# A change to a kernel

A Trainium2 kernel in Tile. Each change is traced through the code before it is run; then its result is given, and at the end why.

## The inputs

From the reference program:

~~~python
D_MODEL = 1024
BATCH = 1
SEQ = 512
DEPTH = 2
RW_HEADS = 8
RW_HEAD_DIM = 64
RW_WIDTH = RW_HEADS * RW_HEAD_DIM
RW_DECAY_LORA = 64
RW_ICLR_LORA = 64
RW_GATE_LORA = 128
RW_COLS = 3 * RW_WIDTH + RW_DECAY_LORA + RW_ICLR_LORA + RW_GATE_LORA
RW_GN_EPS = 64e-5
DA_HEADS = 4
DA_HEAD_DIM = 64
DA_WIDTH = DA_HEADS * 2 * DA_HEAD_DIM
DA_COLS = 3 * DA_WIDTH
DA_BLOCK = 128
GD_HEADS = 4
GD_HEAD_DIM = 128
GD_WIDTH = GD_HEADS * GD_HEAD_DIM
GD_CONV = 4
GD_CHUNK = 64
GD_COLS = 3 * GD_WIDTH + 2 * GD_HEADS + GD_WIDTH
N_BRANCH = 3
BRANCH_WIDTH = 512
GATE_COLS = N_BRANCH * D_MODEL
IN_COLS = RW_COLS + DA_COLS + GD_COLS + GATE_COLS
D_FF = 2816
ALPHA = (2.0 * DEPTH) ** 0.25
BETA = (8.0 * DEPTH) ** -0.25
kernel_name = "hybrid_rwkv7_diffattn_gdn_macaron_deepnorm"
F32 = jnp.float32
~~~

The reference program's inputs, by name, type and shape:

~~~text
x: float32 [1, 512, 1024]
ffn1_w_in: float32 [2, 1024, 5632]
ffn1_w_out: float32 [2, 2816, 1024]
ln1_g: float32 [2, 1024]
ln1_b: float32 [2, 1024]
mix_w_in: float32 [2, 1024, 8456]
rw_shift_mu: float32 [2, 1792]
rw_w0: float32 [2, 512]
rw_w_up: float32 [2, 64, 512]
rw_a0: float32 [2, 512]
rw_a_up: float32 [2, 64, 512]
rw_g_up: float32 [2, 128, 512]
rw_k_k: float32 [2, 512]
rw_k_a: float32 [2, 512]
rw_r_k: float32 [2, 8, 64]
rw_ln_g: float32 [2, 512]
rw_ln_b: float32 [2, 512]
da_lam_q1: float32 [2, 64]
da_lam_k1: float32 [2, 64]
da_lam_q2: float32 [2, 64]
da_lam_k2: float32 [2, 64]
da_norm_g: float32 [2, 128]
gd_conv_w: float32 [2, 4, 1536]
gd_a_log: float32 [2, 4]
gd_dt_bias: float32 [2, 4]
gd_norm_g: float32 [2, 128]
mix_w_branch: float32 [2, 3, 512, 1024]
mix_w_out: float32 [2, 1024, 1024]
ln2_g: float32 [2, 1024]
ln2_b: float32 [2, 1024]
ffn2_w_in: float32 [2, 1024, 5632]
ffn2_w_out: float32 [2, 2816, 1024]
ln3_g: float32 [2, 1024]
ln3_b: float32 [2, 1024]
~~~

## The kernel

This version passes the check below. Parts that the changes do not touch are left out, as marked.

~~~python
import math
from collections import deque
from contextlib import ExitStack
import concourse.bass as bass
import concourse.tile as tile
from concourse import mybir
from concourse._compat import with_exitstack
F32 = mybir.dt.float32
F32R = mybir.dt.float32r
I32 = mybir.dt.int32
ACTF = mybir.ActivationFunctionType
ALU = mybir.AluOpType
AX = mybir.AxisListType
D = 1024
T = 512
NT = T // 128
# ... lines 17 to 32 left out
for _c in "RDRDRRDGGDGG":
    _n = "RDG".index(_c)
    ORDER.append((_n, sum(n == _n for n, _ in ORDER)))
UNIT_COLS = [lambda h: [128 * c for c in (h, 4 + h, 8 + h)],
             lambda h: [DA0 + 128 * c for c in (h, 4 + h, 8 + h)],
             lambda h: [GD0 + 128 * c for c in (4 + h, h, 8 + h)] + [GD0 + 1544 + 128 * h]]
EWF = 3
AB = 1
# ... lines 41 to 47 stand in the diff
T2B = 53
WRB = 4
WPB = 3
class Queue:
    def __init__(self, eng, cost, est):
        self.eng, self.cost, self.est, self.t = eng, cost, est, 0.0
        self.last, self.inorder = None, False
    def __getattr__(self, op):
# ... lines 56 to 67 left out
class Estimate:
# ... lines 69 to 94 left out
    def c_act(self, op, n, k):
        return 80 + n / 1.2 + (94 if any(hasattr(k.get(x), "tensor") for x in ("scale", "bias")) else 0)
# ... lines 97 to 113 left out
class Net:
    def __init__(self, ctx, tc, a):
# ... lines 116 to 127 left out
        self.ps = pool("ps", 8 - PJB, space=bass.MemoryType.PSUM)
        self.consts()
    def t2(self, shape=(128, 512), dt=F32, name="t2"):
        return self.t2p.tile(list(shape), dt, tag="t2", name=name)
    def psum(self, shape=(128, 512), name="ps"):
        return self.ps.tile(list(shape), F32, tag="ps", name=name)
    def sm(self, n, name, bufs=None):
        return self.smp.tile([128, n], F32, tag=name, name=name, bufs=bufs)
    def m128(self, name):
        return self.smp.tile([128, 128], F32, tag="m", name=name, bufs=12)
    def mm(self, out, lhsT, rhs, **kw):
        return self.nc.tensor.matmul(out, lhsT, rhs, **kw)
    def tr(self, out, in_, ident):
        return self.nc.tensor.transpose(out, in_, ident)
    def consts(self):
        nc, c = self.nc, self.const
        P = 128
        self.ones = c.tile([P, P], F32, name="ones")
        nc.gpsimd.memset(self.ones, 1.0)
        self.ident = c.tile([P, P], F32, name="ident")
        nc.gpsimd.affine_select(out=self.ident, in_=self.ones, pattern=[[-1, P]], compare_op=ALU.is_equal,
# ... lines 149 to 151 left out
    def more_consts(self):
        nc, c = self.nc, self.const
        P = 128
        def tri(name, sign, base):
            m = c.tile([P, P], F32, name=name)
            nc.gpsimd.affine_select(out=m, in_=self.ones, pattern=[[-sign, P]], compare_op=ALU.is_ge,
                                    fill=0.0, base=base, channel_multiplier=sign)
            return m
        self.m_gt = tri("m_gt", 1, -1)
        self.m_le = tri("m_le", -1, 0)
        self.r_gt, self.r_le = (c.tile([P, P], F32R, name=n) for n in ("r_gt", "r_le"))
        nc.gpsimd.tensor_copy(out=self.r_gt, in_=self.m_gt)
        nc.gpsimd.tensor_copy(out=self.r_le, in_=self.m_le)
        self.r_id = c.tile([P, P], F32R, name="r_id")
        nc.gpsimd.tensor_copy(out=self.r_id, in_=self.ident)
        self.neg = c.tile([P, 2, 2, P], F32R, name="neg")
        for i, m in enumerate((self.m_gt, self.m_le)):
# ... lines 169 to 180 stand in the diff
            for j in range(3):
                nc.gpsimd.affine_select(out=self.m3[r, j, :], in_=self.ones[r, 0:64], pattern=[[1, 64]],
                                        compare_op=ALU.is_ge, fill=0.0, base=-1 if j == 0 else 0, channel_multiplier=-1)
        self.bd = c.tile([P, P], F32, name="bd")
        nc.gpsimd.memset(self.bd, 0.0)
        nc.gpsimd.memset(self.bd[0:64, 0:64], 1.0)
        nc.gpsimd.memset(self.bd[64:128, 64:128], 1.0)
        self.r_bd = c.tile([P, P], F32R, name="r_bd")
        nc.gpsimd.tensor_copy(out=self.r_bd, in_=self.bd)
        b, nb = 16, P // 32
        self.lev = c.tile([P, P], F32, name="lev")
        nc.gpsimd.memset(self.lev, 0.0)
        v = self.lev.rearrange("p (n h b) -> p n h b", h=2, b=b)[:, :, 0, :]
        nc.gpsimd.memset(v, 1.0)
        nc.gpsimd.affine_select(out=v, in_=v, pattern=[[-2 * b, nb], [0, b]], compare_op=ALU.is_ge,
# ... lines 196 to 210 stand in the diff
        nc.gpsimd.affine_select(out=self.ndist, in_=self.ndist, pattern=[[-1, 512]], compare_op=ALU.is_ge,
                                fill=-1e30, base=384, channel_multiplier=1)
        self.mhalf = c.tile([P, 16], F32, name="mhalf")
        nc.gpsimd.memset(self.mhalf, -0.5)
    def bc(self, m, n):
        return m[:, None, :].to_broadcast([128, n, m.shape[-1]])
    def rsqrt(self, out, in_, scale, eps, n):
        nc = self.nc
        nc.vector.tensor_scalar(out=out, in0=in_, scalar1=scale, scalar2=eps, op0=ALU.mult, op1=ALU.add)
# ... lines 220 to 232 left out
    def ahead(self, n, split=True):
        while self.plan and self.plan[0] is not None and len(self.ready) + len(self.raw) < n + LOADED:
            self.raw.append(self.load(*self.plan.popleft()))
        while split and self.raw and len(self.ready) < n:
            self.ready.append(self.parts(*self.raw.popleft()))
    def load(self, src, nk):
        raw = self.wrp.tile([128, 1024], F32, tag="wr", name="wr")[:, 0:nk * src.shape[1]]
        self.nc.sync.dma_start(out=raw.rearrange("p (k c) -> p k c", k=nk), in_=src.rearrange("(k p) c -> p k c", p=128))
        return raw, nk
    def parts(self, raw, nk, early=False):
        nc = self.nc
        n = raw.shape[-1]
        if n == 32 * KD:
            raw = raw.rearrange("p (k c) -> p k c", k=nk)[:, :, 0:8]
            w = self.wp.tile([128, 1024], F32R, tag="wh", name="wab")[:, 0:16 * KD].rearrange("p (k c) -> p k c", k=nk)
            nc.scalar.copy(out=w[:, :, 0:8], in_=raw)
            nc.vector.tensor_tensor(out=w[:, :, 8:16], in0=raw, in1=w[:, :, 0:8].bitcast(F32), op=ALU.subtract)
            return [w[:, k, :] for k in range(nk)]
        if early:
            hi, lo = ([self.t2(dt=F32R, name="we") for _ in range(2)] for _ in range(2))
# ... lines 253 to 255 left out
        for i, (h, l) in enumerate(zip(hi, lo)):
            nc.scalar.copy(out=h, in_=raw[:, m * i:m * i + m])
            nc.vector.tensor_tensor(out=l, in0=raw[:, m * i:m * i + m], in1=h.bitcast(F32), op=ALU.subtract)
        return [[t.rearrange("p (k c) -> p k c", c=n // nk)[:, k, :] for t in ts for k in range(nk // len(ts))]
                for ts in (hi, lo)]
    def plan_col(self, wd, c0):
        (self.plan if self.nearly >= EARLY else self.first).append((wd[:, c0:c0 + 128], 8))
        self.nearly += 1
    def plan_out(self, wd, k0, n):
        for half in range(2):
            for kp in range(0, n, 2):
                self.plan.append((wd[(k0 + kp) * 128:(k0 + kp + 2) * 128, 512 * half:512 * half + 512], 2))
    def plan_ffn(self, w_in, w_out):
        self.nearly = 0
        for g0, g1 in GROUPS:
# ... lines 271 to 275 left out
            else:
                self.plan.append(None)
    def plan_mix(self, wm, wb, wo):
        self.nearly = 0
        for c0 in [128 * 12, 128 * 13]:
            self.plan_col(wm, c0)
        for i, (n, h) in enumerate(ORDER):
            if i == AB:
                self.plan.append((wm[:, GD0 + 1536:GD0 + 1568], 8))
# ... lines 285 to 300 left out
        self.mm(out, lh[0], rh[0], start=first, stop=False)
        self.mm(out, lh[0], rh[1], start=False, stop=False)
        self.mm(out, lh[1], rh[0], start=False, stop=last)
    def split(self, src, name, n=512):
# ... lines 305 to 307 left out
        nc.scalar.copy(out=hi, in_=src)
# ... lines 309 to 311 left out
    def halves(self, src, out, scale=1.0):
# ... lines 313 to 340 left out
    def ln(self, xt, lnp, short):
        nc = self.nc
        st = self.sm(12, "lnst")
# ... lines 344 to 347 left out
        rs = self.sm(2, "lnrs")
# ... lines 349 to 389 left out
    def early_proj(self, half):
        s = slice(256 * half, 256 * half + 256)
        for i, wc in enumerate(self.ew):
            if half == 0:
                self.early.append(self.ps.tile([128, 512], F32, tag="pj", name="pe", bufs=PJB))
# ... lines 395 to 400 left out
        for tt in (2, 3):
# ... lines 402 to 423 left out
    def out_acc(self, lhs, scale, acc):
        n = len(lhs)
        for half in range(2):
            ps = [self.psum(name="oa") for _ in range(NT)]
# ... lines 428 to 442 left out
    def out_last(self, lhs, scale, acc, g, b, out=None):
# ... lines 444 to 452 left out
        for tt in range(NT):
# ... lines 454 to 470 left out
    def seven_lhs(self, t, odd):
        TT = self.nc.vector.tensor_tensor
# ... lines 473 to 477 left out
        TT(out=r1[:, a], in0=t[:, b], in1=odd[:, b], op=ALU.add)
        TT(out=r1[:, b], in0=r1[:, a], in1=t[:, a], op=ALU.subtract)
        x3 = self.split(r1, "sa")
        TT(out=r2[:, a], in0=t[:, a], in1=t[:, b], op=ALU.subtract)
        TT(out=r2[:, b], in0=odd[:, a], in1=r1[:, b], op=ALU.subtract)
# ... lines 483 to 490 left out
    def seven_rhs(self, B):
        TT = self.nc.vector.tensor_tensor
# ... lines 493 to 522 left out
        bank = lambda tag, n: [self.ps.tile([128, 512], F32, tag=tag, name="oa", bufs=n) for _ in range(2)]
# ... lines 524 to 553 left out
    def ffn(self, w_out, g, b, out=None):
        nc = self.nc
        acc = [[None, None] for _ in range(NT)]
        for g0, g1 in GROUPS:
            hs = []
            seven = g1 <= SEVEN
            for j in range(g0, g1):
# ... lines 561 to 579 left out
                if seven and j == g0:
                    B = [self.seven_load(w_out, g0)]
# ... lines 582 to 591 left out
    def load_x(self, x):
# ... lines 593 to 604 left out
        for tt in (2, 3):
            load(tt)
            raw.append(self.load(*self.first.popleft()))
        p = self.psum(name="warm")
        for _ in range(5):
            self.mm(p[:, 0:128], self.ident, self.ident, start=True, stop=True)
        for tt in range(2):
# ... lines 612 to 616 left out
    def params(self, l):
        nc, a = self.nc, self.a
        rows = self.m128("rows")
# ... lines 620 to 637 left out
        pt = self.prm.tile([128, 128], F32, tag="pt", name="pt")
        nc.vector.tensor_copy(out=pt, in_=p)
        P = {k: (lambda c0: (lambda j=0: pt[:, c0 + j:c0 + j + 1]))(c) for k, c in col.items()}
# ... lines 641 to 643 left out
        def derive(name, src, cnt, s1, s2):
            nonlocal n
            c = col[src]
            nc.vector.tensor_scalar(out=dv[:, n:n + cnt], in0=pt[:, c:c + cnt], scalar1=s1, scalar2=s2,
                                    op0=ALU.mult, op1=ALU.add)
            P[name] = (lambda c0: (lambda j=0: dv[:, c0 + j:c0 + j + 1]))(n)
# ... lines 650 to 658 left out
        self.P = P
# ... lines 660 to 666 left out
        nc.scalar.copy(out=self.gup[0], in_=gup)
        nc.vector.tensor_tensor(out=self.gup[1], in0=gup, in1=self.gup[0].bitcast(F32), op=ALU.subtract)
        lq = self.t2((128, 4, 64), name="lq")
        for j, nm in enumerate(("lam_q1", "lam_q2", "lam_k1", "lam_k2")):
            nc.sync.dma_start(out=lq[:, j, :], in_=a["da_" + nm][l][None, :].to_broadcast([128, 64]))
        nc.vector.tensor_tensor(out=lq[:, 0:2, :], in0=lq[:, 0:2, :], in1=lq[:, 2:4, :], op=ALU.mult)
        ls = self.prm.tile([128, 3], F32, tag="ls", name="ls")
        nc.vector.tensor_reduce(out=ls[:, 0:2], in_=lq[:, 0:2, :], axis=AX.X, op=ALU.add)
        nc.scalar.activation(out=ls[:, 0:2], in_=ls[:, 0:2], func=ACTF.Exp)
        nc.vector.tensor_scalar(out=ls[:, 2:3], in0=ls[:, 1:2], scalar1=self.lam_init, scalar2=None, op0=ALU.subtract)
        nc.vector.tensor_tensor(out=ls[:, 2:3], in0=ls[:, 2:3], in1=ls[:, 0:1], op=ALU.subtract)
        self.nlam = ls[:, 2:3]
        self.dtb = self.prm.tile([128, 4], F32, tag="dtb", name="dtb")
        self.nea = self.prm.tile([128, 4], F32, tag="nea", name="nea")
        nc.sync.dma_start(out=self.dtb, in_=a["gd_dt_bias"][l][None, :].to_broadcast([128, 4]))
# ... lines 682 to 767 stand in the diff
        nc = self.nc
        t = self.t2(name="sh")
        nc.scalar.activation(out=t, in_=p, func=ACTF.Identity, scale=self.P["omu"](j))
        nc.vector.scalar_tensor_tensor(out=t[:, 1:T], in0=p[:, 0:T - 1], scalar=self.P["mu"](j), in1=t[:, 1:T],
                                       op0=ALU.mult, op1=ALU.add)
        return t
    def rw_col(self, j):
        return self.shift((yield from self.proj()), j)
    def rw_lora(self):
        nc = self.nc
        t = yield from self.rw_col(12)
        nc.scalar.activation(out=t[0:64, :], in_=t[0:64, :], func=ACTF.Tanh)
        self.wdad = self.twice(t, "wdad")
        t = yield from self.rw_col(13)
        nc.scalar.activation(out=t, in_=t, func=ACTF.Tanh, scale=0.5)
        nc.vector.tensor_scalar(out=t, in0=t, scalar1=0.5, scalar2=0.5, op0=ALU.mult, op1=ALU.add)
        self.gd = self.split(t, "gd")
    def tok4(self, src, name):
        p = self.psum(name="tk")
        for tt in range(NT):
            self.tr(p[:, 128 * tt:128 * tt + 128], src[:, 128 * tt:128 * tt + 128], self.ident)
        t = self.t2((128, 4, 128), name=name)
        self.nc.scalar.copy(out=t.rearrange("p a b -> p (a b)"), in_=p)
        return t
    def rw_pair(self, j, r, k, v):
        nc, P, t2 = self.nc, self.P, self.t2
        TT = nc.vector.tensor_tensor
        STT = nc.vector.scalar_tensor_tensor
        cw = -math.exp(-0.5) / 2
        cs = slice(128 * j, 128 * j + 128)
# ... lines 798 to 800 left out
        quad = lambda name: [t2((128, 2, 2, 128), name=name) for _ in range(2)]
        pw = self.psum(name="pw")
        self.mm64(pw, self.lora, self.wdad, 0, cs, slice(0, T))
        lw = t2(name="lw")
        nc.scalar.activation(out=lw, in_=pw, func=ACTF.Tanh, scale=0.5, bias=P["hw0"](j))
        nc.vector.tensor_scalar(out=lw, in0=lw, scalar1=cw, scalar2=cw, op0=ALU.mult, op1=ALU.add)
        AR = quad("AR")
        for h in range(2):
            nc.scalar.activation(out=AR[h][:, :, 0, :], in_=hv(k, h), func=ACTF.Identity, scale=P["k_k"](j))
        p = self.psum((128, 4, 128), "pkk")
        for tt in range(NT):
            self.tr(p[:, tt, :], AR[tt // 2][:, tt % 2, 0, :], self.ident)
        sq = t2(name="sq")
        nc.scalar.activation(out=sq, in_=p.rearrange("p t c -> p (t c)"), func=ACTF.Square)
        G = t2(name="G")
        for c in range(8):
            s = slice(64 * c, 64 * c + 64)
            nc.vector.tensor_tensor_scan(out=G[:, s], data0=self.ones[:, 0:64], data1=lw[:, s],
                                         initial=0.0, op0=ALU.mult, op1=ALU.add)
        VU, KB = ([t2((128, 4, 128), name=n) for _ in range(2)] for n in ("VU", "KB"))
        p = self.psum((128, 4, 128), "pv2")
        for tt in range(NT):
            self.tr(p[:, tt, :], v[:, 128 * tt:128 * tt + 128], self.ident)
        for q in range(2):
            qs = slice(64 * q, 64 * q + 64)
            nc.scalar.copy(out=VU[q][qs], in_=p[qs])
        yield
        pa = self.psum(name="pa")
        self.mm64(pa, self.lora, self.wdad, 1, cs, slice(0, T))
        ta = t2(name="ta")
        nc.scalar.activation(out=ta, in_=pa, func=ACTF.Tanh, scale=0.5, bias=P["ha0"](j))
        E = lw
        nc.scalar.activation(out=E, in_=G, func=ACTF.Exp)
        nc.scalar.activation(out=G, in_=G, func=ACTF.Exp, scale=-1.0)
        Ef = self.sm(8, "Ef", bufs=4)
        nc.gpsimd.tensor_copy(out=Ef, in_=c8(E)[:, :, 63])
        n2 = self.sm(8, "n2", bufs=4)
        nn2 = self.sm(8, "nn2", bufs=4)
        nc.vector.tensor_reduce(out=n2, in_=c8(sq), axis=AX.X, op=ALU.add)
        nc.vector.tensor_scalar(out=n2, in0=n2, scalar1=1e-6, scalar2=None, op0=ALU.add)
        nc.vector.reciprocal(out=n2, in_=n2)
        nc.vector.tensor_scalar(out=nn2, in0=n2, scalar1=-1.0, scalar2=None, op0=ALU.mult)
        be = t2(name="be")
        for h in range(2):
            STT(out=hv(be, h), in0=hv(ta, h), scalar=1.0, in1=AR[h][:, :, 0, :], op0=ALU.add, op1=ALU.mult)
        STT(out=be, in0=be, scalar=0.5, in1=G, op0=ALU.mult, op1=ALU.mult)
        nc.scalar.activation(out=ta, in_=ta, func=ACTF.Identity, scale=P["hka"](j), bias=P["oka"](j))
        TT(out=k, in0=k, in1=ta, op=ALU.mult)
        STT(out=sq, in0=r, scalar=P["r_k"](j), in1=k, op0=ALU.mult, op1=ALU.mult)
        kap = k
        nc.gpsimd.tensor_tensor(out=kap, in0=k, in1=G, op=ALU.mult)
        for h in range(2):
            TT(out=c4(AR[h][:, :, 0, :])[:, :, :, 1:64], in0=c4(AR[h][:, :, 0, :])[:, :, :, 1:64],
               in1=c4(hv(E, h))[:, :, :, 0:63], op=ALU.mult)
            nc.gpsimd.tensor_tensor(out=AR[h][:, :, 1, :], in0=hv(r, h), in1=hv(E, h), op=ALU.mult)
        yield
        pb = self.psum(name="pb")
        for i, t in enumerate(self.split(sq, "sq")):
# ... lines 859 to 876 stand in the diff
        for tt in range(NT):
            self.tr(p[:, tt, :], kap[:, 128 * tt:128 * tt + 128], self.ident)
        for q in range(2):
            qs = slice(64 * q, 64 * q + 64)
            nc.scalar.copy(out=KB[q][qs], in_=p[qs])
        p = self.psum((128, 4, 128), "pb")
        for tt in range(1, NT):
            self.tr(p[:, tt, :], be[:, 128 * tt - 64:128 * tt + 64], self.ident)
# ... lines 885 to 891 stand in the diff
            for tp in range(2):
                for q in range(2):
                    c = slice(256 * h + 128 * tp + 64 * q, 256 * h + 128 * tp + 64 * q + 64)
                    qs = slice(64 * q, 64 * q + 64)
                    os = slice(64 - 64 * q, 128 - 64 * q)
                    for e in range(2):
                        rs = slice(64 * e, 64 * e + 64)
                        self.mm(ps[e][qs, tp, 0:2 + q:1 + q, :], kap[rs, c], AR[h][rs, tp, :, qs], start=True, stop=True)
                        self.mm(ps[e][os, tp, 1 + q, :], be[rs, c], AR[h][rs, tp, 1, qs], start=True, stop=True)
            for e in range(2):
                M = t2((128, 512), name="M")
                Sh.append(M[:, 384:512])
                M = M[:, 0:384].rearrange("p (t c i) -> p t c i", t=2, c=3)
                TT(out=M, in0=ps[e], in1=self.m3[:, None, :, :].to_broadcast([128, 2, 3, 64]), op=ALU.mult)
                Ms[e].append(M)
            yield
        nb = nn2[:, :, None].to_broadcast([128, 8, 64])
        R = [t2((128, 4, 2, 64), name="R") for _ in range(2)]
        R8 = [t.rearrange("p t e i -> p (t e) i") for t in R]
        p = self.psum((128, 4, 2, 64), "pMV")
        for tt in range(NT):
            for e in range(2):
                for q in range(2):
                    qs = slice(64 * q, 64 * q + 64)
                    self.mm(p[qs, tt, e, :], Ms[e][tt // 2][qs, tt % 2, 0, :], VU[q][qs, tt, 64 * e:64 * e + 64], start=True, stop=True)
        TT(out=R8[0], in0=p.rearrange("p t e i -> p (t e) i"), in1=nb, op=ALU.mult)
        yield
        p = self.psum((128, 4, 128), "paT")
# ... lines 920 to 938 stand in the diff
        S3 = t2((128, 3, 128), name="S")
        Sh += [S3[:, c, :] for c in range(3)]
        Ss = [None]
        for c in range(8):
            tt, q = c // 2, c % 2
            os = slice(64 - 64 * q, 128 - 64 * q)
            S = Ss[c]
            if c > 0:
                pU = self.psum((128, 128), "pU")
                self.mm(pU, W[:, tt, :], S, start=True, stop=True)
                TT(out=VU[q][os, tt, :], in0=pU[os, :], in1=U0[os, tt, :], op=ALU.add)
            else:
                nc.scalar.copy(out=VU[q][os, tt, :], in_=U0[os, tt, :])
            yield
            if c < 7:
                pS = self.psum((128, 128), "pS")
                self.mm(pS, KB[q][:, tt, :], VU[q][:, tt, :], start=True, stop=True)
                Sn = Sh[c]
                src = pS
                if c > 0:
                    src = Sn
                    TT(out=Sn, in0=pS, in1=S, op=ALU.add)
                STT(out=Sn, in0=src, scalar=Ef[:, c:c + 1], in1=self.bd, op0=ALU.mult, op1=ALU.mult)
                Ss.append(Sn)
# ... lines 963 to 965 left out
        for tt in range(NT):
            h, tp = tt // 2, tt % 2
            for q in range(2):
                qs = slice(64 * q, 64 * q + 64)
                S = Ss[2 * tt + q]
                for e in range(2):
                    self.mm(pY[qs, tt, 64 * e:64 * e + 64], Ms[e][h][:, tp, 1 + q, :], VU[q][:, tt, 64 * e:64 * e + 64],
                            start=e == 0, stop=S is None, skip_group_check=True)
                if S is not None:
                    self.mm(pY[qs, tt, :], AR[h][:, tp, 1, qs], S, start=False, stop=True, skip_group_check=True)
        nc.scalar.copy(out=Y, in_=pY)
        yield
        st = self.sm(16, "gn")
        Yg = Y.rearrange("p t (e i) -> p (t e) i", e=2)
        b64 = lambda t: t[:, :, None].to_broadcast([128, 8, 64])
        nc.vector.tensor_reduce(out=st[:, 0:8], in_=Yg, axis=AX.X, op=ALU.add)
        nc.vector.tensor_scalar(out=st[:, 0:8], in0=st[:, 0:8], scalar1=1.0 / 64, scalar2=None, op0=ALU.mult)
        TT(out=Yg, in0=Yg, in1=b64(st[:, 0:8]), op=ALU.subtract)
        sq = t2((128, 8, 64), name="ysq")
        nc.scalar.activation(out=sq, in_=Yg, func=ACTF.Square)
        yield
        nc.vector.tensor_reduce(out=st[:, 8:16], in_=sq, axis=AX.X, op=ALU.add)
        self.rsqrt(st[:, 8:16], st[:, 8:16], 1.0 / 64, GN_EPS, 8)
        yield
        TT(out=Yg, in0=Yg, in1=b64(st[:, 8:16]), op=ALU.mult)
        yield
        p = self.psum(name="pyT")
        for tt in range(NT):
# ... lines 994 to 997 left out
        nc.scalar.activation(out=y, in_=p, func=ACTF.Identity, scale=P["ln_g"](j), bias=P["ln_b"](j))
        TT(out=y, in0=y, in1=bv, op=ALU.add)
        TT(out=y, in0=y, in1=pg, op=ALU.mult)
        self.ys[0][j] = y
    def gdn_ab(self):
        nc = self.nc
        w = self.w()
        p = self.ps.tile([128, 512], F32, tag="pj", name="pab", bufs=PJB)
        for k in range(KD):
            self.mm(p[0:16, :], w[k], self.xTh[:, k, :], start=k == 0, stop=False)
            self.mm(p[0:16, :], w[k], self.xTl[:, k, :], start=False, stop=k == KD - 1)
# ... lines 1009 to 1011 left out
        nc.scalar.copy(out=ab, in_=p[0:16])
        self.active.append([3, self.gdn_scalars(ab), 0.0])
    def gdn_scalars(self, ab):
# ... lines 1015 to 1017 left out
        for tt in range(NT):
# ... lines 1019 to 1055 left out
        nc.scalar.activation(out=self.eG, in_=p3, func=ACTF.Exp)
    def gdn_conv(self, ct):
        nc, P, t2 = self.nc, self.P, self.t2
        STT = nc.vector.scalar_tensor_tensor
        p = yield from self.proj()
        c = t2(name="cv")
        nc.scalar.activation(out=c, in_=p, func=ACTF.Identity, scale=P["conv"](36 + ct))
        for s in (1, 2, 3):
            STT(out=c[:, s:T], in0=p[:, 0:T - s], scalar=P["conv"](12 * (3 - s) + ct), in1=c[:, s:T],
                op0=ALU.mult, op1=ALU.add)
        t = t2(name="ct")
        nc.scalar.activation(out=t, in_=c, func=ACTF.Tanh, scale=0.5)
        STT(out=t, in0=t, scalar=1.0, in1=c, op0=ALU.add, op1=ALU.mult)
        return t
    def gdn_z(self):
        p = yield from self.proj("pz")
        sz = self.t2(name="sz")
        self.nc.scalar.activation(out=sz, in_=p, func=ACTF.Tanh, scale=0.5)
        self.nc.vector.scalar_tensor_tensor(out=sz, in0=sz, scalar=1.0, in1=p, op0=ALU.add, op1=ALU.mult)
        return sz
    def gdn_head(self, h, k, q, v, sz):
        nc, P, t2 = self.nc, self.P, self.t2
        TT = nc.vector.tensor_tensor
        STT = nc.vector.scalar_tensor_tensor
# ... lines 1080 to 1082 left out
        for j in range(2):
            p = self.psum((128, 4, 128), "kqT")
            for tt in range(NT):
                self.tr(p[:, tt, :], KQ[j][:, 128 * tt:128 * tt + 128], self.ident)
            for tt in range(NT):
                nc.scalar.activation(out=self.m128("gsq"), in_=p[:, tt, :], func=ACTF.Square,
                                     accum_out=nrm[:, 4 * j + tt:4 * j + tt + 1])
            if j == 0:
                nc.scalar.copy(out=Kt, in_=p)
# ... lines 1092 to 1096 left out
        TT(out=bs, in0=nrm[:, 0:4], in1=self.beta[:, :, h], op=ALU.mult)
        TT(out=bn2, in0=bs, in1=nrm[:, 0:4], op=ALU.mult)
        TT(out=kws, in0=bn2, in1=eG[:, 0, :], op=ALU.mult)
# ... lines 1100 to 1102 left out
        L = t2((128, 4, 128), name="gL")
        iT = t2((128, 4, 128), name="giT")
        for tp in range(2):
            gr = [t2((128, 2, 2, 128), dt=F32R, name="gr") for _ in range(2)]
            for e in range(2):
                for q in range(2):
                    g1 = self.g2[e][:, 2 * tp + q, h:h + 1]
                    nc.vector.tensor_scalar(out=gr[e][:, 0, q, :], in0=self.m_gt, scalar1=g1, scalar2=None, op0=ALU.mult)
# ... lines 1111 to 1113 left out
            self.mm(pd, self.r_id, self.neg, start=True, stop=False, skip_group_check=True)
            for e in range(2):
                self.mm(pd[:, 0], self.r_le, gr[e][:, 0], start=False, stop=e == 1, skip_group_check=True)
            for e in range(2):
                self.mm(pd[:, 1], self.r_gt, gr[e][:, 1], start=False, stop=e == 1, skip_group_check=True)
            dc = t2((128, 2, 2, 128), name="dc")
            nc.scalar.activation(out=dc, in_=pd, func=ACTF.Exp)
            yield
            pk = self.psum((128, 2, 2, 128), "pk")
            for q in range(2):
                tt = 2 * tp + q
                s = slice(128 * tt, 128 * tt + 128)
                for j in range(2):
                    self.mm(pk[:, j, q, :], KQ[0][:, s], KQ[j][:, s], start=True, stop=True)
                STT(out=L[:, tt, :], in0=pk[:, 0, q, :], scalar=bn2[:, tt:tt + 1], in1=dc[:, 0, q, :],
# ... lines 1129 to 1135 stand in the diff
            s = slice(128 * tt, 128 * tt + 128)
            z = Z[:, s]
            rv = self.m128("rv")
            nc.vector.tensor_scalar(out=rv, in0=Vt[:, tt, :], scalar1=bs[:, tt:tt + 1], scalar2=0.5,
                                    op0=ALU.mult, op1=ALU.mult)
            if tt > 0:
                rk = self.m128("rk")
                nc.vector.tensor_scalar(out=rk, in0=Kt[:, tt, :], scalar1=kws[:, tt:tt + 1], scalar2=-1.0,
# ... lines 1144 to 1146 left out
                self.mm(pw, rk, z, start=True, stop=True)
                nw = self.m128("nw")
                nc.scalar.copy(out=nw, in_=pw)
            yield
            pv = self.psum((128, 128), "pv")
            self.mm(pv, z, rv, start=True, stop=tt == 0)
            if tt > 0:
                self.mm(pv, nw, S, start=False, stop=True)
            vn = self.m128("vn")
            nc.vector.tensor_copy(out=vn, in_=pv)
            if tt < NT - 1:
                kd = self.m128("kd")
# ... lines 1159 to 1161 left out
            if tt < NT - 1:
                pS = self.psum((128, 128), "pgS")
                self.mm(pS, kd, vn, start=True, stop=True)
                Sn = self.smp.tile([128, 128], F32, tag="S", name="gS", bufs=4)
                if tt > 0:
                    STT(out=Sn, in0=S, scalar=eG[:, 2, tt:tt + 1], in1=pS, op0=ALU.mult, op1=ALU.add)
# ... lines 1168 to 1172 left out
            self.mm(po[:, 0, :], iT[:, tt, :], vn, start=True, stop=True)
            if tt > 0:
                self.mm(po[:, 1, :], KQ[1][:, s], Sp, start=True, stop=True)
                nc.scalar.activation(out=o, in_=po[:, 1, :], func=ACTF.Identity, scale=eG[:, 0, tt:tt + 1])
                TT(out=o, in0=o, in1=po[:, 0, :], op=ALU.add)
            else:
                nc.scalar.copy(out=o, in_=po[:, 0, :])
            sq = self.m128("gosq")
            nc.scalar.activation(out=sq, in_=o, func=ACTF.Square, scale=nqs[:, tt:tt + 1], accum_out=ss[:, tt:tt + 1])
        self.rsqrt(ss, ss, 1.0 / 128, 1e-6, 4)
        TT(out=ss, in0=ss, in1=nqs, op=ALU.mult)
        p = yield from self.norm_T(O, ss)
        y = t2(name="y")
        STT(out=y, in0=p, scalar=P["hgng"](), in1=sz, op0=ALU.mult, op1=ALU.mult)
        self.ys[2][h] = y
    def norm_T(self, O, rs):
        nc = self.nc
        for tt in range(NT):
            nc.vector.tensor_scalar(out=O[:, tt, :], in0=O[:, tt, :], scalar1=rs[:, tt:tt + 1], scalar2=None, op0=ALU.mult)
        yield
        p = self.psum(name="pyT")
        for tt in range(NT):
            self.tr(p[:, 128 * tt:128 * tt + 128], O[:, tt, :], self.ident)
        return p
    def da_col(self, ct):
        p = yield from self.proj()
        if ct < 4:
            return self.halves(p, [self.t2(dt=F32R, name="dq") for _ in range(2)], 2.0 ** (2 * ct - 1))
# ... lines 1201 to 1203 left out
        self.nc.scalar.copy(out=t, in_=p)
        return t
    def da_head(self, h, q, k, v):
        nc, P, t2 = self.nc, self.P, self.t2
        STT = nc.vector.scalar_tensor_tensor
# ... lines 1209 to 1211 left out
        rs = self.sm(4, "drs")
# ... lines 1213 to 1299 left out
    def unit(self, n, h):
        while sum(it[0] < 3 for it in self.active) >= WIDTH:
            self.pump(True)
        cols = (h, 4 + h, 8 + h)
        if n == 0:
            mixer, cols = self.rw_pair, [self.rw_col(c) for c in cols]
        elif n == 1:
            mixer, cols = self.da_head, [self.da_col(c) for c in cols]
        else:
            mixer, cols = self.gdn_head, [self.gdn_conv(c) for c in (4 + h, h, 8 + h)] + [self.gdn_z()]
# ... lines 1310 to 1331 left out
        for _ in main:
# ... lines 1333 to 1374 left out
~~~

## The check

Each version is built for the chip and then run in the instruction-level simulator with its race detector on. The run must end, and the outputs must be finite and agree with the reference within bounds. A version can fail by a data race, a semaphore race, a deadlock, NaN or inf, wrong values, a read of memory that it has not written, or a refusal by the build. The simulator fills memory that was never written with NaN and refuses most reads of bytes that still belong to an earlier tile. Tile gives a tile its slot at its first write; tiles of one tag take their slots in the order in which the code first writes them, while other ready work may be reordered; a deadlock over slots is found when the kernel is built. The race detector takes semaphore waits and drains, with what follows from them, as order. Queue order serves between TensorE's matmuls and transposes, except in the row-tile case below; on another engine it does not order a compute instruction's write after an earlier compute instruction's read, whatever the distance. It also counts as data races, when nothing orders them, two engines on one PSUM bank and 32-partition quadrant, reads included; two matmuls from different row tiles of one tiling mode into one bank and quadrant; and two Pool instructions in which different Q7 cores both read or both write the same 16 partitions, the cores being counted from each operand's start partition. A wait on an engine's compute instruction covers its earlier compute instructions. Most reads of SBUF or PSUM bytes last written under another tensor's name are refused, padding included.

## Change 1, to the kernel above

~~~diff
--- before.py
+++ after.py
@@ -41,7 +41,6 @@
 LATE = 11
 AHEAD = 2
 LOADED = 1
-BLK = 8 * (16 * 128 + 16)
 WIDTH = 4
 CAP = 1300.0
 PJB = 3
@@ -169,12 +168,6 @@
             for j in range(2):
                 nc.gpsimd.tensor_scalar(out=self.neg[:, i, j, :], in0=m, scalar1=1e30, scalar2=-1e30, op0=ALU.mult,
                                         op1=ALU.add)
-        def pair(name, src, r0):
-            m = c.tile([P, P], F32, name=name)
-            nc.gpsimd.tensor_copy(out=m, in_=src)
-            nc.gpsimd.memset(m[r0:r0 + 64, 64 - r0:128 - r0], 0.0)
-            return m
-        self.b_gt = pair("b_gt", self.m_gt, 64)
         self.m3 = c.tile([P, 3, 64], F32, name="m3")
         for h in range(2):
             r = slice(64 * h, 64 * h + 64)
@@ -196,15 +189,17 @@
                                 fill=0.0, base=-b, channel_multiplier=1)
         nc.gpsimd.affine_select(out=v, in_=v, pattern=[[2 * b, nb], [0, b]], compare_op=ALU.is_ge,
                                 fill=0.0, base=2 * b - 1, channel_multiplier=-1)
+        self.lev64 = c.tile([P, 64], F32, name="lev64")
+        for q in range(2):
+            nc.gpsimd.tensor_copy(out=self.lev64[64 * q:64 * q + 64, :], in_=self.lev[64 * q:64 * q + 64, 64 * q:64 * q + 64])
         zt = self.t2(name="zt")
         nc.gpsimd.memset(zt, 0.0)
-        self.xd, self.nxd = [], 0
-        for _ in range(3):
-            t = self.tc.dram_tile([8 * BLK], F32, name="Xd")
-            nc.sync.dma_start(out=t[0:128 * 1024].rearrange("(p c) -> p c", p=128)[:, 0:512], in_=zt)
-            nc.sync.dma_start(out=t[0:128 * 1024].rearrange("(p c) -> p c", p=128)[:, 512:1024], in_=zt)
-            nc.sync.dma_start(out=t[128 * 1024:].rearrange("(p c) -> p c", p=128), in_=zt[:, 0:8])
-            self.xd.append(t)
+        self.xd, self.nxd = {False: [], True: []}, 0
+        for whole in (False, True, False, True):
+            t = self.tc.dram_tile([128 * 520], F32, name="Xd")
+            nc.sync.dma_start(out=t[0:128 * 512].rearrange("(p c) -> p c", p=128), in_=zt)
+            nc.sync.dma_start(out=t[128 * 512:].rearrange("(p c) -> p c", p=128), in_=zt[:, 0:8])
+            self.xd[whole].append(t)
         self.ndist = c.tile([P, 512], F32, name="ndist")
         nc.gpsimd.iota(self.ndist, pattern=[[1, 512]], base=-384, channel_multiplier=-1,
                        allow_small_or_imprecise_dtypes=True)
@@ -682,86 +677,98 @@
         nc.sync.dma_start(out=self.nea, in_=a["gd_a_log"][l][None, :].to_broadcast([128, 4]))
         nc.scalar.activation(out=self.nea, in_=self.nea, func=ACTF.Exp)
         nc.vector.tensor_scalar(out=self.nea, in0=self.nea, scalar1=-1.0, scalar2=None, op0=ALU.mult)
-    def inverse(self, Ls, whole):
-        nc = self.nc
-        n = len(Ls)
-        r4 = lambda t: t.rearrange("p (n i) -> p n i", n=4)
-        blk = lambda t, b: t[:, 128 * b:128 * b + 128]
-        Ld = self.tc.dram_tile([8 * BLK], F32, name="Ld")
-        Xd = self.xd[self.nxd % len(self.xd)]
+    def inverse(self, L, whole):
+        nc = self.nc
+        n, m = (4, 128) if whole else (8, 64)
+        nb = 8 * n
+        r = lambda t: t.rearrange("p (n i) -> p n i", n=n)
+        H = [slice(0, 64), slice(64, 128)]
+        cols = lambda q: H[q] if whole else H[0]
+        st = 16 * m + 16
+        Ld = self.tc.dram_tile([128 * 520], F32, name="Ld")
+        xd = self.xd[whole]
+        Xd = xd[self.nxd % len(xd)]
         self.nxd += 1
-        full = lambda t, e: bass.AP(t.tensor, t.offset + 4 * e * BLK, [[128, 128], [BLK, 4], [1, 128]])
-        diag = lambda t: bass.AP(t.tensor, t.offset, [[BLK // 8, 32 * n], [128, 16], [1, 16]])
+        if whole:
+            full = lambda t, d: [(bass.AP(t.tensor, t.offset, [[m, 128], [8 * st, n], [1, m]]), r(d))]
+        else:
+            full = lambda t, d: [(bass.AP(t.tensor, t.offset + q * 4 * n * st, [[m, 64], [4 * st, n], [1, m]]), r(d)[H[q]])
+                                 for q in range(2)]
+        diag = lambda t: bass.AP(t.tensor, t.offset, [[st, nb], [m, 16], [1, 16]])
         B = self.t2((128, 2, 16, 16), name="LX")
-        Lb, Xb = B[0:32 * n, 0], B[0:32 * n, 1]
-        Tb = self.m128("Tb")[0:32 * n]
+        Lb, Xb = B[0:nb, 0], B[0:nb, 1]
+        Tb = self.m128("Tb")[0:nb]
         nc.gpsimd.memset(Xb, 1.0)
         nc.gpsimd.affine_select(out=Xb, in_=Xb, pattern=[[1, 16], [-1, 16]], compare_op=ALU.is_equal,
                                 fill=0.0, base=0, channel_multiplier=0)
-        for e in range(n):
-            nc.sync.dma_start(out=full(Ld, e), in_=r4(Ls[e]))
+        for d, t in full(Ld, L):
+            nc.sync.dma_start(out=d, in_=t)
         nc.sync.dma_start(out=Lb, in_=diag(Ld))
         yield
-        mLs = []
         for i in range(15):
             if i % 4 == 3:
                 yield
             if i == 7:
-                for L in Ls:
-                    mLs.append(self.t2(name="imL"))
-                    nc.gpsimd.tensor_tensor(out=r4(mLs[-1]), in0=r4(L), in1=self.bc(self.lev, 4), op=ALU.mult)
-            m = 15 - i
-            t = Tb[:, 0:m * (i + 1)].rearrange("p (a b) -> p a b", a=m)
-            nc.vector.tensor_tensor(out=t, in0=Lb[:, i + 1:16, i:i + 1].to_broadcast([32 * n, m, i + 1]),
-                                    in1=Xb[:, i:i + 1, 0:i + 1].to_broadcast([32 * n, m, i + 1]), op=ALU.mult)
+                mL = self.t2((128, n, 64), name="imL")
+                for q in range(2) if whole else range(1):
+                    s = H[q] if whole else slice(0, 128)
+                    nc.gpsimd.tensor_tensor(out=mL[s], in0=r(L)[s, :, cols(q)],
+                                            in1=self.lev64[s, None, :].to_broadcast([64 if whole else 128, n, 64]), op=ALU.mult)
+            k = 15 - i
+            t = Tb[:, 0:k * (i + 1)].rearrange("p (a b) -> p a b", a=k)
+            nc.vector.tensor_tensor(out=t, in0=Lb[:, i + 1:16, i:i + 1].to_broadcast([nb, k, i + 1]),
+                                    in1=Xb[:, i:i + 1, 0:i + 1].to_broadcast([nb, k, i + 1]), op=ALU.mult)
             nc.vector.tensor_tensor(out=Xb[:, i + 1:16, 0:i + 1], in0=Xb[:, i + 1:16, 0:i + 1], in1=t, op=ALU.subtract)
         nc.sync.dma_start(out=diag(Xd), in_=Xb)
         yield
-        X = [self.t2(name="iX") for _ in Ls]
-        for e in range(n):
-            nc.sync.dma_start(out=r4(X[e]), in_=full(Xd, e))
-        yield
-        Z = [self.t2(name="iZ") for _ in Ls]
-        for e in range(n):
-            nc.vector.transpose(out=Z[e], in_=X[e])
-        for e in range(n):
-            mL = mLs[e]
-            p = self.psum(name="ip")
-            for b in range(4):
-                self.mm(blk(p, b), blk(mL, b), blk(Z[e], b), start=True, stop=True)
-            nc.scalar.copy(out=mL, in_=p)
+        X = self.t2(name="iX")
+        for d, t in full(Xd, X):
+            nc.sync.dma_start(out=t, in_=d)
+        yield
+        Z = self.t2(name="iZ")
+        L4, X4, Z4 = r(L), r(X), r(Z)
+        nc.vector.transpose(out=Z, in_=X)
+        p = self.psum((128, n, 64), name="ip")
+        for b in range(n):
+            for q in range(2):
+                self.mm(p[H[q], b, :], mL[H[q], b, :], Z4[H[q], b, cols(q)], start=True, stop=True)
+        nc.scalar.copy(out=mL, in_=p)
+        yield
+        p = self.psum((128, n, 64), name="ip")
+        for b in range(n):
+            for q in range(2):
+                self.mm(p[H[q], b, :], X4[H[q], b, cols(q)], mL[H[q], b, :], start=True, stop=True)
+        for q in range(2) if whole else range(1):
+            s = H[q] if whole else slice(0, 128)
+            nc.vector.tensor_tensor(out=Z4[s, :, cols(q)], in0=Z4[s, :, cols(q)], in1=p[s], op=ALU.subtract)
+        nc.vector.transpose(out=X, in_=Z)
+        yield
+        for w, at in ((32, (0, 64)),) + (((64, (0,)),) if whole else ()):
+            c0 = lambda a: a if whole else 0
+            pt = self.t2((128, n, w), name="ipt")
+            p = self.psum((128, n, w), name="ip")
+            for b in range(n):
+                for a in at:
+                    c = c0(a)
+                    self.mm(p[a:a + w, b, :], L4[a + w:a + 2 * w, b, c:c + w], Z4[a + w:a + 2 * w, b, c + w:c + 2 * w],
+                            start=True, stop=True)
+            for a in at:
+                nc.scalar.copy(out=pt[a:a + w], in_=p[a:a + w])
             yield
-            pz = self.psum(name="ip")
-            for b in range(4):
-                self.mm(blk(pz, b), blk(X[e], b), blk(mL, b), start=True, stop=True)
-            nc.vector.tensor_tensor(out=Z[e], in0=Z[e], in1=pz, op=ALU.subtract)
-            nc.vector.transpose(out=X[e], in_=Z[e])
-            yield
-        for w, at in ((32, (0, 64)),) + (((64, (0,)),) if whole else ()):
-            pts = []
-            for e in range(n):
-                L4, Z4 = r4(Ls[e]), r4(Z[e])
-                pts.append(self.t2((128, 4, w), name="ipt"))
+            p = self.psum((128, n, w), name="ip")
+            for b in range(n):
                 for a in at:
-                    p = self.psum((128, 4, w), name="ip")
-                    for b in range(4):
-                        self.mm(p[a:a + w, b, :], L4[a + w:a + 2 * w, b, a:a + w], Z4[a + w:a + 2 * w, b, a + w:a + 2 * w],
-                                start=True, stop=True)
-                    nc.scalar.copy(out=pts[e][a:a + w], in_=p[a:a + w])
-            yield
-            for e in range(n):
-                X4, Z4, pt = r4(X[e]), r4(Z[e]), pts[e]
-                for a in at:
-                    p = self.psum((128, 4, w), name="ip")
-                    for b in range(4):
-                        self.mm(p[a:a + w, b, :], X4[a:a + w, b, a:a + w], pt[a:a + w, b, :], start=True, stop=True)
-                    nc.vector.tensor_scalar(out=Z4[a:a + w, :, a + w:a + 2 * w], in0=p[a:a + w], scalar1=-1.0,
-                                            scalar2=None, op0=ALU.mult)
-                if whole and w == 32:
-                    p = self.psum((128, 4, w), name="ip")
-                    for b in range(4):
-                        self.mm(p[w:2 * w, b, :], pt[0:w, b, :], X4[0:w, b, 0:w], start=True, stop=True)
-                    nc.scalar.activation(out=X4[w:2 * w, :, 0:w], in_=p[w:2 * w], func=ACTF.Copy, scale=-1.0)
+                    c = c0(a)
+                    self.mm(p[a:a + w, b, :], X4[a:a + w, b, c:c + w], pt[a:a + w, b, :], start=True, stop=True)
+            for a in at:
+                c = c0(a)
+                nc.vector.tensor_scalar(out=Z4[a:a + w, :, c + w:c + 2 * w], in0=p[a:a + w], scalar1=-1.0,
+                                        scalar2=None, op0=ALU.mult)
+            if whole and w == 32:
+                p = self.psum((128, n, w), name="ip")
+                for b in range(n):
+                    self.mm(p[w:2 * w, b, :], pt[0:w, b, :], X4[0:w, b, 0:w], start=True, stop=True)
+                nc.scalar.activation(out=X4[w:2 * w, :, 0:w], in_=p[w:2 * w], func=ACTF.Copy, scale=-1.0)
             yield
         return Z
     def shift(self, p, j):
@@ -859,18 +866,20 @@
             self.mm(pb, self.r_bd, t, start=i == 0, stop=i == 1)
         bv = v
         TT(out=bv, in0=v, in1=pb, op=ALU.mult)
-        Ls = [t2((128, 4, 128), name="L") for _ in range(2)]
-        ps = [self.psum((128, 4, 128), "pL") for _ in range(2)]
+        Lc = t2((128, 2, 4, 64), name="L")
+        ps = [self.psum((128, 4, 64), "pL") for _ in range(2)]
         for tt in range(NT):
             for e in range(2):
                 rs = slice(64 * e, 64 * e + 64)
-                self.mm(ps[e][:, tt, :], AR[tt // 2][rs, tt % 2, 0, :], be[rs, 128 * tt:128 * tt + 128], start=True, stop=True)
+                for q in range(2):
+                    qs = slice(64 * q, 64 * q + 64)
+                    self.mm(ps[e][qs, tt, :], AR[tt // 2][rs, tt % 2, 0, qs], be[rs, 128 * tt + 64 * q:128 * tt + 64 * q + 64],
+                            start=True, stop=True)
         for e in range(2):
-            for tt in range(NT):
-                STT(out=Ls[e][:, tt, :], in0=ps[e][:, tt, :], scalar=n2[:, 2 * tt + e:2 * tt + e + 1], in1=self.b_gt,
-                    op0=ALU.mult, op1=ALU.mult)
-        yield
-        inv = self.inverse([L.rearrange("p a b -> p (a b)") for L in Ls], False)
+            TT(out=Lc[:, e], in0=ps[e], in1=n2.rearrange("p (t e) -> p e t", e=2)[:, e, :, None].to_broadcast([128, 4, 64]),
+               op=ALU.mult)
+        yield
+        inv = self.inverse(Lc.rearrange("p e t i -> p (e t i)"), False)
         next(inv)
         yield
         p = self.psum((128, 4, 128), "pk")
@@ -885,7 +894,7 @@
         self.mm(p[64:128, 0, :], be[:, 0:64], self.ident, start=True, stop=True)
         nc.scalar.copy(out=KB[0][64:128], in_=p[64:128])
         nc.scalar.copy(out=KB[1][0:64, 0:3], in_=p[0:64, 1:4])
-        Z = yield from inv
+        Z = (yield from inv).rearrange("p (e t i) -> p e t i", e=2, t=4)
         Ms, Sh = [[], []], []
         for h in range(2):
             ps = [self.psum((128, 2, 3, 64), "pM") for _ in range(2)]
@@ -920,19 +929,21 @@
         for tt in range(NT):
             self.tr(p[:, tt, :], AR[tt // 2][:, tt % 2, 0, :], self.ident)
         TT(out=R8[1], in0=p.rearrange("p t (e i) -> p (t e) i", e=2), in1=nb, op=ALU.mult)
-        p = self.psum((128, 4, 128), "pW")
-        for tt in range(NT):
-            for e in range(2):
-                self.mm(p[64 * e:64 * e + 64, tt, :], R[1][:, tt, e, :], Z[e][:, 128 * tt:128 * tt + 128], start=True, stop=True)
         U0, W = (t.rearrange("p t e i -> p t (e i)") for t in R)
+        ps = [self.psum((128, 4, 64), "pW") for _ in range(2)]
+        for tt in range(NT):
+            for q in range(2):
+                qs = slice(64 * q, 64 * q + 64)
+                for e in range(2):
+                    self.mm(ps[q][64 * e:64 * e + 64, tt, :], R[1][qs, tt, e, :], Z[qs, e, tt, :], start=True, stop=True)
         for q in range(2):
-            nc.scalar.copy(out=W[:, :, 64 - 64 * q:128 - 64 * q], in_=p[:, :, 64 * q:64 * q + 64])
+            nc.scalar.copy(out=W[:, :, 64 - 64 * q:128 - 64 * q], in_=ps[q])
         p = self.psum((128, 4, 128), "pU0")
         for tt in range(NT):
             for e in range(2):
                 for q in range(2):
-                    c = 2 * tt + q
-                    self.mm(p[64 - 64 * q:128 - 64 * q, tt, 64 * e:64 * e + 64], Z[e][:, 64 * c:64 * c + 64], R[0][:, tt, e, :],
+                    qs = slice(64 * q, 64 * q + 64)
+                    self.mm(p[64 - 64 * q:128 - 64 * q, tt, 64 * e:64 * e + 64], Z[qs, e, tt, :], R[0][qs, tt, e, :],
                             start=True, stop=True)
         nc.scalar.copy(out=U0, in_=p)
         yield
@@ -1129,7 +1140,7 @@
                     op0=ALU.mult, op1=ALU.mult)
             TT(out=iT[:, 2 * tp:2 * tp + 2, :], in0=pk[:, 1], in1=dc[:, 1], op=ALU.mult)
         yield
-        Z, = yield from self.inverse([L.rearrange("p a b -> p (a b)")], True)
+        Z = yield from self.inverse(L.rearrange("p a b -> p (a b)"), True)
         S = None
         O = t2((128, 4, 128), name="gO")
         for tt in range(NT):
~~~

### Trace

1. Hunks in order.
- Hunk 1 removes `BLK`.
- Hunk 2 removes `pair` and `b_gt`.
- Hunk 3 adds `lev64` (two Pool copies). `xd` becomes two DRAM tiles per mode, 128*520 floats each, zeroed from `zt`.
- Hunk 4 rewrites `inverse` for one L: n, m = (4,128) or (8,64), new DRAM patterns, 64-row matmuls, and one PSUM tile shared by both values of `q` or `a`.
- Hunk 5 builds `Lc` [128,2,4,64] from 64x64 matmuls in `ps[e]`, without the mask.
- Hunk 6 views Z as [p,e,t,i].
- Hunk 7 gives `pW` one PSUM tile per q; the `pU0` matmuls now read only partitions `qs`.
- Hunk 8 adapts the GDN call.

2. Removed names. `BLK` and `b_gt` appear in no remaining printed line. Use inside the left-out lines cannot be seen.

3. `lev64`. Is it a race between Pool cores? For q=1 `out` and `in_` both start at partition 64, and `lev` was written from partition 0. With cores counted from each operand's start partition, partitions 64-79 are core 0 for this copy and core 4 for the `lev` writers. That pair is read after write, which Tile orders with a semaphore. The two copies touch disjoint partitions, 0-63 and 64-127, so they do not meet each other. Earlier Pool accesses to `lev` include in-place reads by `affine_select`; the copy depends on the last of these, and a wait on an instruction covers its earlier ones.

4. DRAM sizes. Whole: st = 16*128+16 = 2064, nb = 32. `full` reaches 127*128 + 3*16512 + 127 = 65919. `diag` reaches 31*2064 + 15*128 + 15 = 65919. Both are below 66560.
Not whole: st = 1040, nb = 64. q=1 starts at 4*8*1040 = 33280 and reaches 33280 + 63*64 + 7*4160 + 63 = 66495. `diag` reaches 63*1040 + 960 + 15 = 66495. The zeroing covers 65536 + 1024 = 66560 floats, so `Xd` is written throughout.

5. Does `diag` hit diagonal blocks? Not whole: block j inside matrix b sits at b*4160 + 16j*64 + 16j = (4b+j)*1040, a multiple of st. Index 32 is 33280, the start of q=1. Whole: b*16512 + j*(2048+16) = (8b+j)*2064. Every byte `diag(Ld)` reads was written by `full(Ld, L)`. Separate tiles per mode keep the off-diagonal zeros intact.

6. Missing mask. The elimination reads `Lb[:, i + 1:16, i:i + 1]`, which is strictly lower. `lev` keeps rows 32n+16..32n+31 in columns 32n..32n+15: the first select needs p-32n-16 >= 0 and the second 32n+31-p >= 0. The w=32 step reads `L4[a + w:a + 2 * w, b, c:c + w]`, also below the diagonal. The upper triangle is therefore never used, and dropping `b_gt` leaves the values unchanged. The scale index matches as well: `(t e) -> e t` gives column 2*tt+e.

7. `mL` multiply on Pool, whole, q=1: `mL[s]`, `r(L)[s, ...]` and `lev64[s]` all start at 64. With not whole, one instruction starts at partition 0 and reads `lev64` 64-127 as cores 4-7. A GDN head reads the same partitions from start 64 as cores 0-3. Two reads of a constant carry no data dependency, so an RW inverse and a GDN inverse may form the "different cores both read" race. It is possible only where no wait chain links them. In `ORDER` "RDRDRRDGGDGG" the R and G units can overlap, and the scheduling lines are left out. This stays a possible fault, and it would be met late.

8. Hunk 5 matmuls. The row tile is `rs` (start 64e) and the output is `ps[e][qs]`. Each row tile has its own PSUM tile, and q changes only the column tile. This is closed by `ps = [... for _ in range(2)]`.

9. First `ip` stage. `p[H[q], b, :]` with lhsT `mL[H[q], ...]`: q=0 is row tile 0 writing partitions 0-63, q=1 is row tile 64 writing 64-127. They share a bank but use different quadrants, and the check counts bank and quadrant together. Size is 8*64*4 = 2048 bytes, one bank. Both halves are written before `nc.scalar.copy(out=mL, in_=p)`. The second stage has the same layout.

10. w=32 stage. a=0 has lhsT at partitions 32-63 writing `p[0:32]`; a=64 has lhsT at 96-127 writing `p[64:96]`. These are quadrants 0 and 2, disjoint. The second product uses rows 0-31 into quadrant 0 and rows 64-95 into quadrant 2. The copies read only `p[a:a + w]`, which was written. For not whole, c = 0, so a=64 uses rows 96-127 with columns 0:32 of L and 32:64 of Z, which is right for the compact layout. The w=64 stage has a single a.

11. `pW`. Row tile is `qs`, output `ps[q][64 * e:64 * e + 64]`. One tile per row tile, e being the column tile. All 128 partitions are written before the copy. The values equal the old block-diagonal product.

12. `pU0`. One tile `p = self.psum((128, 4, 128), "pU0")`, 2048 bytes, one bank. Run tt=0: e=0,q=0 has row tile 0 into partitions 64-127; q=1 has row tile 64 into partitions 0-63; e=1 repeats this in columns 64:128; tt=3 is the same. Row tile 0 always writes quadrants 2-3 and row tile 64 always quadrants 0-1. Within this loop no quadrant sees two row tiles. The Trainium skill, PSUM — Partial Sum Buffer, records the collision for different row tiles on one bank × quadrant, so the check's rule is not met here.

13. Do different row tiles meet across PSUM tiles that reuse a bank? The tag "ps" rotates slots. A new tile's first write waits for the release of the earlier tile, which depends on its ACT or DVE reader, and that reader waited on the matmuls. Every new PSUM tile has such a reader, and the release covers all accessors of the tile.

14. Two engines on one bank. In the rewritten stages each `p` is read by one engine only. The reads follow all matmuls into that tile.

15. Transposes. `nc.vector.transpose` acts on 32x32 blocks (the Trainium skill, VectorE: DVE Perf Modes). At both calls X and Z are nonzero only in diagonal 32-blocks. In compact form rows 64q+32j pair with columns 32j, and each block stays in place, so the result holds. X is fully written by the two DMAs over H[0] and H[1].

16. Slots. RW now holds one of each of L, mL, X, Z, pt instead of two. `pW` holds two "ps" slots out of 8-3 = 5, the same count as `pL`, and both are evacuated in the same stretch of code.

17. Weighing. Bounds, values, written bytes and PSUM row-tile use close. The riskiest PSUM access is `pU0`, closed by the output slice `64 - 64 * q`. The open item is step 7: `lev64` is read from partition 0 by RW and from partition 64 by GDN. That is a race unless chains of waits order the two Pool reads. The sixth unit (R) and the eighth (G) can be active together with `WIDTH = 4`. Each Pool multiply waits on DVE work, which covers earlier DVE instructions. The first-stage matmuls consume `mL` and the following DVE subtract depends on them, but that subtract comes several yields later. An interleaved GDN `L` can be written before it, leaving the two reads without an order. The previous code read `lev` from partition 0 in both modes, so this hazard is new. Frequent Pool-to-DVE waits may still close it. The forecast is a data race on these reads, with a pass as the close alternative.

Verdict before the run: it fails with a data race (chance of passing: 45 in 100).

### Result

The version passed the check.

## Why change 1 passed

A near version failed with a data race:

~~~text
PsumBankConflict: PSUM bank conflict (core 0): PE WRITE(pL_3623) and the earlier PE WRITE(pL_3623) both use PSUM bank 4, partitions 0-31, and nothing orders them: the earlier instruction is PE instruction #1981 and engine PE is only synchronized with PE instructions through #1950. PSUM collision: two Tensor Engine matmuls from different row tiles (stationary operands at SBUF partitions 0 and 64, tiling mode 64x64) write the same PSUM bank quadrant (partitions 0-63 and 0-63) without ordering. The PE array runs different row tiles of one tiling mode concurrently; on trn2 this is NRT error 1004 (PSUM_COLLISION) at 4 or more fp32 columns per matmul and silently wrong sums at 1-2 columns.
[cut]
~~~

From that version to this one:

~~~diff
--- before.py
+++ after.py
@@ -868,13 +868,15 @@
         TT(out=bv, in0=v, in1=pb, op=ALU.mult)
         Lc = t2((128, 2, 4, 64), name="L")
-        p = self.psum((128, 2, 4, 64), "pL")
-        for e in range(2):
-            rs = slice(64 * e, 64 * e + 64)
-            for tt in range(NT):
+        ps = [self.psum((128, 4, 64), "pL") for _ in range(2)]
+        for tt in range(NT):
+            for e in range(2):
+                rs = slice(64 * e, 64 * e + 64)
                 for q in range(2):
                     qs = slice(64 * q, 64 * q + 64)
-                    self.mm(p[qs, e, tt, :], AR[tt // 2][rs, tt % 2, 0, qs], be[rs, 128 * tt + 64 * q:128 * tt + 64 * q + 64],
+                    self.mm(ps[e][qs, tt, :], AR[tt // 2][rs, tt % 2, 0, qs], be[rs, 128 * tt + 64 * q:128 * tt + 64 * q + 64],
                             start=True, stop=True)
-        TT(out=Lc, in0=p, in1=n2.rearrange("p (t e) -> p e t", e=2)[:, :, :, None].to_broadcast([128, 2, 4, 64]), op=ALU.mult)
+        for e in range(2):
+            TT(out=Lc[:, e], in0=ps[e], in1=n2.rearrange("p (t e) -> p e t", e=2)[:, e, :, None].to_broadcast([128, 4, 64]),
+               op=ALU.mult)
         yield
         inv = self.inverse(Lc.rearrange("p e t i -> p (e t i)"), False)
@@ -929,11 +931,12 @@
         TT(out=R8[1], in0=p.rearrange("p t (e i) -> p (t e) i", e=2), in1=nb, op=ALU.mult)
         U0, W = (t.rearrange("p t e i -> p t (e i)") for t in R)
-        p = self.psum((128, 4, 128), "pW")
+        ps = [self.psum((128, 4, 64), "pW") for _ in range(2)]
         for tt in range(NT):
             for q in range(2):
-                qs, os = slice(64 * q, 64 * q + 64), slice(64 - 64 * q, 128 - 64 * q)
+                qs = slice(64 * q, 64 * q + 64)
                 for e in range(2):
-                    self.mm(p[64 * e:64 * e + 64, tt, os], R[1][qs, tt, e, :], Z[qs, e, tt, :], start=True, stop=True)
-        nc.scalar.copy(out=W, in_=p)
+                    self.mm(ps[q][64 * e:64 * e + 64, tt, :], R[1][qs, tt, e, :], Z[qs, e, tt, :], start=True, stop=True)
+        for q in range(2):
+            nc.scalar.copy(out=W[:, :, 64 - 64 * q:128 - 64 * q], in_=ps[q])
         p = self.psum((128, 4, 128), "pU0")
         for tt in range(NT):
~~~

The weak place is the new 64x64 matmuls, whose stationary operands start at partition 0 or 64. The rule is stated in the message and measured in the Trainium skill, PSUM — Partial Sum Buffer: two matmuls from different row tiles of one tiling mode must not write one bank and quadrant unordered.

The near version used one tile, `p = self.psum((128, 2, 4, 64), "pL")`, of 2*4*64*4 = 2048 bytes, one bank. The row tile comes from `rs` (e) and the output partitions from `qs`. At q=0, e=0 and e=1 both wrote partitions 0-63, in different columns. This matches the message: `pL_3623` against itself, bank 4, operands at partitions 0 and 64.

`ps = [self.psum((128, 4, 64), "pL") for _ in range(2)]` with output `ps[e][qs, tt, :]` gives each row tile its own tile and bank. The near version's single `pW` tile had the same shape of fault: row tile `qs`, output `64 * e`. The message, cut as printed, names only `pL`. `ps[q]` closes it.

`pU0` and the `ip` stages still put two row tiles in one bank, on disjoint quadrants. The message counts quadrants, while the AWS guide quoted on that page forbids the same bank outright. The chip case is not run.

The trace in hindsight. Steps 8 and 11 closed the real risk. Step 17 then overrode them with step 7, which had called the `lev64` reads only "a possible fault". It assumed two things unchecked: that RW and GDN multiplies overlap, which depends on lines left out, and that "leaving the two reads without an order" follows from looking at DVE waits alone.

Pool-on-Pool waits were not counted. In each `inverse`, `affine_select(out=Xb, in_=Xb, ...)` follows `memset(Xb, 1.0)`, and by the check's rule such a wait covers earlier Pool instructions. The passing kernel also reads `self.ones` on Pool from partition 0 in `tri` and from 64 in `self.ones[r, 0:64]`. There the wait of the `self.r_le` copy on `m_le`, which stands before `self.neg`, likely orders them. The `lev64` reads stand in the passing version and raised no race; which wait orders them is not shown.

Step 17 named `pU0` as the riskiest access, whereas the near run failed at `pL`. Step 9's 2048 bytes holds for n=8; whole mode uses 1024. Step 15's two DMAs over H[0] and H[1] likewise hold only for not whole; in whole mode `full` gives one DMA over all 128 partitions, which also writes X fully.

To carry over. When a change splits matmuls into 64-row tiles, tabulate for each PSUM tile the stationary operand's start partition against the output partitions, and confirm that no quadrant of a bank receives two row tiles of one tiling mode unordered. Before forecasting a race between two Pool reads of a constant, count the Pool-on-Pool waits that lie between them.
